# A change to a kernel

A Trainium2 kernel in raw Bass. Each change is traced through the code before it is run; then its result is given, and at the end why.

## The inputs

From the reference program:

~~~python
D_MODEL = 1024
BATCH = 1
SEQ = 512
DEPTH = 1
GRID_W = 64
CTX_LEN = 256
N_HEADS_NA = 8
HEAD_DIM_NA = 64
WIN_H = 8
WIN_W = 16
NA_QCOLS = 16
NA_KCOLS = 32
N_HEADS_MLA = 8
MLA_Q_RANK = 768
MLA_KV_RANK = 256
MLA_NOPE_DIM = 64
MLA_ROPE_DIM = 32
MLA_V_DIM = 64
D_FF = 2816
ROPE_BASE = 10000.0
RMS_EPS = 1e-6
ATTN_QBLOCK = 128
N_MOD = 9
HALF_STEP = 0.5
NA_WIDTH = N_HEADS_NA * HEAD_DIM_NA
MLA_QK_DIM = MLA_NOPE_DIM + MLA_ROPE_DIM
IN_SPLITS = (NA_WIDTH, 2 * NA_WIDTH, 3 * NA_WIDTH, 3 * NA_WIDTH + MLA_Q_RANK,
             3 * NA_WIDTH + MLA_Q_RANK + MLA_KV_RANK,
             3 * NA_WIDTH + MLA_Q_RANK + MLA_KV_RANK + MLA_ROPE_DIM)
IN_COLS = IN_SPLITS[-1] + 2 * D_MODEL
PLE_DIM = 256
ML_HEADS = 4
ML_DQK = 128
ML_DV = 256
ML_CONV = 4
ML_CHUNK = 64
SW_Q_HEADS = 16
SW_KV_HEADS = 4
SW_HEAD_DIM = 64
SW_WINDOW = 128
D_FF_2 = 4 * D_MODEL
EPS = 1e-6
ML_QK_W = ML_HEADS * ML_DQK
ML_V_W = ML_HEADS * ML_DV
SW_Q_W = SW_Q_HEADS * SW_HEAD_DIM
def setup_inputs(seed=0):
    out = dict(first_inputs(seed))
    for name, value in second_inputs(seed + 1).items():
        if name != "x":
            out[name + "_2"] = value
    return out
def setup_inputs(seed=0):
    import zlib
    import numpy as np
    out = dict(_drawn_inputs(seed))
    spreads = {}
    factors = {'norm_g': 4.601,
     'b_gate': 3.954,
     'g_q_lora': 8.0,
     'g_kv_lora': 8.0,
     'rpb': 8.0,
     'mlstm_norm_g_2': 4.099,
     'sinks_2': 36.306,
     'norm_ple_g_2': 35.088}
    for name, (base, spread) in spreads.items():
        noise = np.random.default_rng([zlib.crc32(name.encode()), seed]).standard_normal(out[name].shape)
        drawn = base * np.exp(spread * noise) if base else spread * noise
        out[name] = jnp.asarray(drawn.astype(out[name].dtype))
    for name, factor in factors.items():
        out[name] = (out[name] * factor).astype(out[name].dtype)
    return out
~~~

## The kernel

This version passes the check below. Parts that the changes do not touch are left out, as marked.

~~~python
from contextlib import ExitStack
import numpy as np
import concourse.bass as bass
from concourse import mybir
F32 = mybir.dt.float32
ALU = mybir.AluOpType
ACT = mybir.ActivationFunctionType
AX = mybir.AxisListType
P = 128
D = 1024
KC = D // P
S = 512
CTX = 256
T = S + CTX
# ... lines 15 to 18 left out
N_BLK, Q_COLS, K_COLS, WIN_W = 4, 16, 32, 16
K_START = [min(max(j * Q_COLS - WIN_W // 2, 0), GRID_W - K_COLS) for j in range(N_BLK)]
NA_HEADS, NA_D = 8, 64
ML_Q_RANK, ML_KV_RANK, NOPE, ROPE, V_D = 768, 256, 64, 32, 64
QK_D = NOPE + ROPE
# ... lines 24 to 32 left out
UNITS = [
    ("up1", FF, UNIT), ("down1", 16, 11 * P),
    ("proj", 10, UNIT), ("kr", 1, KC * QK_D), ("uq", 4, 2 * QR * QK_D), ("ukv_k", 1, NA_HEADS * KVR * NOPE),
# ... lines 36 to 45 left out
STREAM = [
# ... lines 47 to 52 left out
    ("ukv_k", "ukv_k", 0, 1, NA_HEADS * KVR * NOPE), ("ukv_v", "ukv_v", 0, 1, KVR * 512),
# ... lines 54 to 166 left out
CONST, N_CONST = _places([("ident", P), ("ones", P), ("rot", QK_D), ("cos", S), ("sin", S), ("select", 4 * P),
                          ("na_mask", N_BLK * K_COLS), ("sw_mask", 2 * P), ("causal", P)])
# ... lines 169 to 179 left out
def build(nc, xT, cB, w_ada, params, consts, weights, rpb, pT, out):
    with ExitStack() as ctx:
# ... lines 182 to 185 left out
        def view(t, at, a, b):
            return t[:, at:at + a * b].rearrange("p (a b) -> p a b", a=a)
        bank = ctx.enter_context(nc.psum_tensor("banks", [P, 8, 512], F32))
# ... lines 189 to 193 left out
        tmp_t = sb("scratch_b", 2 * T)
# ... lines 195 to 197 left out
        bias_t = sb("rpb_rows", NA_HEADS * GRID_H * BIAS_W)
        BIAS = bias_t[:, :].rearrange("p (h a w) -> p h a w", h=NA_HEADS, a=GRID_H)
# ... lines 200 to 202 left out
        stat = sb("stat", 64)
# ... lines 204 to 209 left out
        TMP = view(tmp_t, 0, 2, T)
        SCALE_ROWS = ((0, 3), (3, 6), (6, 8))
        SQ5 = view(sq_t, 0, 3, S)
        TMP5 = view(tmp_t, 0, 3, S)
        MODS = mods_t[:, :].rearrange("p (m c) -> p m c", c=2)
        COEF = coef_t[:, :].rearrange("p (g k c) -> p g k c", g=6, c=2)
        PE2 = view(p_sb, 0, 2, S)
        CS = view(bias_t, 0, 2, D)
        def context_square(k):
            return sq_t[:, k * CTX:(k + 1) * CTX] if k < 6 else tmp_t[:, S + (k - 6) * CTX:S + (k - 5) * CTX]
        ADA_HEAD = view(big, 0, 2 * KC, D)
        ADA_ROW = [bias_t[:, 2 * D:3 * D], p_sb[:, :]]
        def par(name, i=0, n=1, rows=P):
            return prm[0:rows, PARAM[name] + i:PARAM[name] + i + n]
        def con(name, i, n, rows=P):
            return cst[0:rows, CONST[name] + i:CONST[name] + i + n]
        ident, ones = con("ident", 0, P), con("ones", 0, P)
        eps = par("eps")
        HID = view(big, 0, PHASE1, T)
        HR1 = [HID, view(big, PHASE1 * T, PHASE1, T)]
        QA = view(big, 0, 4, S)
        KA = view(big, 2048, 4, T)
        V_TOKENS = [view(big, 19712, 2, S), PE2]
        CQ = view(big, 10240, QR, S)
        CKV = view(big, 13312, KVR, T)
        KR = big[:, 14848:14848 + T]
        VN = view(big, 5120, 10, 512)
        KM = view(big, 2048, NA_HEADS, T)
        OM = view(big, 8192, 4, S)
        QM = view(big, 15616, NA_HEADS, S)
        VM = view(big, 10240, 6, 512)
        NA_ROWS = view(big, 15616, 6, 512)
        NA_TURNED = view(big, 18688, 4, 512)
        NA_BIAS = view(p_sb, 0, 2, 512)
# ... lines 244 to 249 stand in the diff
        def head_of(u):
            return 2 * (u // 8) + u % 2, u // 2 % 4
        PM = view(big, 13312, 3, T)
        MR1 = view(big, 2048, KC, S)
        OUT_SQ, NB_SQ = view(big, 8192, KC, HALF), view(big, 10240, KC, HALF)
        HR = [view(big, 0, PHASE, S), view(big, 4096, PHASE, S)]
        HT = [view(big, 8192, 3, 4 * HALF), view(big, 11264, 2, 4 * HALF)]
        TH = view(big, 13312, 3, 4 * HALF)
        MERGE1_TMPS = [bias_t[:, 1536 + 256 * i:1792 + 256 * i] for i in range(6)]
        MERGE2_TMPS = [big[:, 19472 + 256 * i:19728 + 256 * i] for i in range(4)] + [bm_t[:, 0:256], bm_t[:, 256:512]]
        GATES = [sq_t[:, 0:1024], tmp_t[:, 0:1024]]
        IN_PLACE = (0, 1, 4, 5, 6, 7, 10, 11)
        SUMS_AT = {4: (big, 12288, 4), 5: (bias_t, 0, 4), 6: (big, 6144, 2), 7: (big, 10240, 2)}
        def row_sum(buffer, rows, i, p, n=1):
            if buffer in (10, 11) and i == 0:
                return rows[:, 2 * p:2 * (p + n):2, THIRDS:T]
            if buffer in IN_PLACE and i == 0:
                return rows[:, 2 * p:2 * (p + n):2, HALF:S]
            if buffer in (9, 10, 11):
                if buffer == 9:
                    t, at = (cst, 2 * P) if i == 0 else (big, 12672 + (i - 1) * 4 * THIRDS)
                else:
                    t, at = (big, 9216 + 3 * (i - 1) * THIRDS) if buffer == 10 else (big, 12672 + 2 * (i - 1) * THIRDS)
                return t[:, at + p * THIRDS:at + (p + n) * THIRDS].rearrange("p (k t) -> p k t", k=n)
            if buffer == 3:
                return (H if i < 2 else X)[:, i % 2 * 4 + p:i % 2 * 4 + p + n, S:T]
            if buffer == 8:
                if i > 1:
                    return X[:, i % 2 * 4 + p:i % 2 * 4 + p + n, S:T]
                t, at = (tmp_t, i * 4 * HALF + p * HALF) if i == 0 or p < 2 else (bm_t, (p - 2) * HALF)
# ... lines 280 to 286 left out
            elif buffer == 1 and i == 3:
                t, at = (sq_t, 2 * S) if p < 2 else (tmp_t, 2 * S)
# ... lines 289 to 295 left out
        SQA, SQB = sq_t[:, 0:2 * S], tmp_t[:, 0:2 * S]
# ... lines 297 to 327 left out
        def tmps(v):
            s = v % 2
            if v < V_FFN1:
                t = (sq_t, tmp_t)[s]
# ... lines 332 to 350 left out
        MINUS_M = [rs[:, 0:S], bm_t[:, :]]
        NUM_SQ = view(big, 19472, 2, S)
        landed = [sem(f"weights_landed_{i}") for i in range(RING)]
        unit_begun = sem("unit_begun")
        inputs_landed, rpb_landed, stored = sem("inputs_landed"), sem("rpb_landed"), sem("output_stored")
        consts_landed, gates_landed = sem("consts_landed"), sem("late_gates_landed")
        half_landed = [sem("tokens_landed_0"), sem("tokens_landed_1")]
        N_LOADS = 2
        dve_c, act_c = sem("dve_chain"), sem("act_chain")
        def stages(count, name, *signals):
            shared = {s: sem(f"{name}_{s}") for s in signals}
            return [dict(shared, base=i * KC, turn=i) for i in range(count)]
        def st(name, *signals):
            return stages(1, name, *signals)[0]
        ada = st("ada", "c_landed", "c_ctx_landed", "silu", "landed0", "landed1", "landed2", "landed3", "landed4", "pair_landed0", "pair_landed1", "done", "got")
        p_landed = sem("p_landed")
        up1 = st("up1", "done", "act", "free")
        out1 = st("sublayer", "done", "free", "sq", "sq_used")
        out1s = [dict(out1, base=i * KC) for i in range(2)]
        out2 = st("add", "done")
        n0 = st("norm_0", "sq", "sq_used", "root", "scaled", "ready")
        na, nb = (st(f"norm_{n}", "y_root", "xnew", "sq", "sq_used", "root", "scaled", "ready") for n in ("a", "b"))
        nas = [dict(na, base=i * KC, turn=i) for i in range(2)]
        na_context = dict(na, base=2 * KC, turn=2)
        nbs = [dict(nb, base=i * KC, turn=i) for i in range(2)]
        late = st("norm_late", "xnew", "sq", "sq_used", "root", "ready", "y_root")
        nmix = [dict(late, base=i * KC, turn=i, scaled_before=i * KC) for i in range(2)]
        nmlp = [dict(late, base=(2 + i) * KC, turn=2 + i, scaled_before=(2 + i) * KC) for i in range(2)]
        nple = dict(late, turn=4, scaled_before=4 * KC)
# ... lines 380 to 386 stand in the diff
        gen = st("mla_gen", "kr", "kr_roped", "q", "qc", "rot4", "rot", "q_roped", "k", "kc", "v", "vc")
        mrg1, mrg2 = stages(2, "merge", "gate", "free")
        ple = st("ple", "done", "gate", "free")
        conv = st("conv", "raw", "mixed", "ready")
        prj2 = st("proj2", "done", "act", "dve")
        gate = st("gates", "pre", "exp", "lf", "soft", "rows", "cols", "ready")
        ml = st("mlstm", "bcast", "minus_m", "diag", "e", "s", "w", "used", "acc", "num", "sq", "ssq", "total", "root", "head")
        og = st("ogate", "done", "act", "gate", "free")
        sums, sums_c, prod = sem("weight_sums"), sem("weight_sums_chain"), sem("fast_products")
        snap, c11, took = sem("first_copied"), sem("c11_taken"), sem("products_taken")
        silued, hid, hts = sem("second_gate"), sem("hidden_done"), sem("row_sums")
        first_done, first_act = sem("first_unit_done"), sem("first_unit_act")
        sq1, sq2, sq3 = (dict(sq, turn=2 * i, done_before=9 * i, added_before=5 * i)
                         for i, sq in enumerate(stages(3, "squares", "done", "added", "used")))
        SQUARES_AFTER = {1: (0,), 2: (1, 2), 3: (3, 4), 4: (5, 6), 5: (7,)}
        SQUARES_LATER = {3: (0, 1), 4: (2, 3, 4), 5: (5, 6, 7)}
        PLE_BANK = (1, 3, 4, 5)
        MIX_SUM = 7
        MIX_SQ, MIX_Y_SQ = view(big, 4096, KC, HALF), view(big, 6144, KC, HALF)
        EMB = view(cst, 2 * P, 4, S)
        EMB_BANK = (3 * (V_FFN3 % 2) + 1, 3 * (V_FFN3 % 2) + 2, 5 - 3 * (V_FFN3 % 2), 7)
        FIRST2 = (V_UP2[2] + 1) % 2
        HALVED_BANK, HALVED1_BANK = ((3 * (vs[0] % 2) + 2, 3 * (vs[1] % 2) + 2, 3 * (vs[0] % 2), 3 * (vs[0] % 2) + 1)
                                     for vs in (HALVED, HALVED1))
        def first2_bank(f, w):
            return 3 * FIRST2 + w if f == 0 else 6 + w
        def first2_rows(f):
            at = 5 * FIRST2 * HALF + f * S
            return bias_t[:, at:at + S]
# ... lines 416 to 425 left out
        def q_blocks(b):
            dst = QA[:, b, :].rearrange("p (j r c) -> p r j c", j=N_BLK, r=GRID_H)
            return dst, bank[:, Q_BANK[b], :].rearrange("p (r j c) -> p r j c", r=GRID_H, j=N_BLK)
# ... lines 429 to 432 left out
        N_WINDOW_LOADS = 2 * N_BLK * 4
# ... lines 434 to 437 left out
        def context_rows(b):
            if 4 <= b < 6:
                return VN[:, 2 * N_BLK:, (b - 4) * 256:(b - 3) * 256]
# ... lines 441 to 471 left out
        def _(sp):
# ... lines 473 to 501 left out
            for name, part, first_unit, count, floats in STREAM:
                n, whole = SEQ[name], 0
                if isinstance(first_unit, tuple):
                    for o in range(count):
                        load_pair(n + o, part, o + sum(first_unit[3:]), *first_unit[0:3])
                    continue
                unit = BASE[part] + first_unit
                if name == "kr":
                    sp.wait_ge(took, 5 * V_PROJ[2])
                    sp.wait_ge(c11, copied_upto(V_PROJ[2] - 1))
                    for j in range(N_BLK):
                        for r in range(4):
                            for c in range(2):
                                sp.dma_start(*window_values(j, r, c)).then_inc(vn_landed, 16)
# ... lines 516 to 544 left out
        def _(pe):
# ... lines 546 to 748 left out
            def transposed(at, rows):
                return nc.tensor.transpose(at, rows, ident)
            def attention(g, units, scores, pieces, turn, values, s_freed, t_banks, o_banks, per_out, together,
# ... lines 752 to 756 left out
                for i in range(units + 3):
# ... lines 758 to 763 left out
                    if 2 <= i < units + 2:
                        u = i - 2
                        pe.wait_ge(g["norm"], u + 1)
# ... lines 767 to 773 left out
                    if i >= 3 and (i - 3) % together == together - 1:
# ... lines 775 to 777 left out
                        if u % per_out == together - 1 and out >= o_banks:
                            pe.wait_ge(g["oc"], out - o_banks + 1)
                        values(u).then_inc(g["pv"], 1)
# ... lines 781 to 821 left out
            turn_over(6, tmp_t)
            pe.wait_ge(inputs_landed, 16 * N_LOADS)
            norm_sums(n0, BOTH[0:1], (6,))
            turn_over(5, tmp_t)
# ... lines 826 to 912 left out
            last.then_inc(proj["done"], 1)
            pe.wait_ge(c11, copied_upto(V_LATER - 1))
            pe.wait_ge(took, 5 * V_LATER)
            pe.wait_ge(proj["act"], 2 + contexts_upto(9))
            def lora_sums():
                pe.wait_ge(proj["act"], 2 + contexts_upto(9) + 1)
                pe.wait_ge(lora["sq_used"], QR + 2)
                nc.tensor.matmul(bank[:, 4, :], ones, SQ[:, 0, 0:S], start=True, stop=True)
                nc.tensor.matmul(bank[:, 5, 0:CTX], ones, SQ[:, 0, S:T], start=True,
                                 stop=True).then_inc(lora["sq_used"], 1)
            def na_scores(u):
                h, j = head_of(u)
                e = NA_D * (h % 2)
                b = NA_S[u % 4]
                q = QA[e:e + NA_D, h // 2, j * P:(j + 1) * P]
                return [lambda: nc.tensor.matmul(bank[:, b, 0:256].rearrange("p (r w) -> p r w", w=K_COLS), q,
                                                 grid_cols(KA[e:e + NA_D, h // 2, 0:S], K_START[j]), start=True, stop=True),
                        lambda: nc.tensor.matmul(bank[:, b, 256:512], q, KA[e:e + NA_D, h // 2, S:T], start=True,
                                                 stop=True)]
            for w in range(16 + 3):
                if w < 16:
                    if w >= 2:
                        pe.wait_ge(ana["max"], 2 * w - 2)
                    even, odd = na_scores(2 * w), na_scores(2 * w + 1)
                    even[0]()
                    odd[0]()
                    even[1]().then_inc(ana["s"], 1)
                    odd[1]().then_inc(ana["s"], 1)
                    if w == 2:
# ... lines 942 to 958 stand in the diff
                    if j == 0 and h >= 4:
                        pe.wait_ge(ana["oc"], h // 2 - 1)
                    for c in range(4):
                        for e in range(2):
                            v = VN[:, 2 * j + c if c < 2 else 6 + c, NA_D * (h + e):NA_D * (h + e + 1)]
                            last = nc.tensor.matmul(bank[NA_D * e:NA_D * (e + 1), 4 + h // 2 % 2, j * P:(j + 1) * P], v,
                                                    NA_TURNED[:, (u + e) % 4, c * P:(c + 1) * P], start=(c == 0),
                                                    stop=(c == 3))
                    last.then_inc(ana["pv"], 1)
            pe.wait_ge(ana["oc"], NA_HEADS // 2)
            pe.wait_ge(gen["rot4"], 1)
            for x, y, c in BOTH:
                last = nc.tensor.matmul(bank[NOPE:QK_D, 6 + c, 0:y - x], ADD4, KR[:, x:y], start=True, stop=True,
                                        tile_position=(0, NOPE))
            last.then_inc(gen["kr"], 1)
            def uq_columns(h, k, a, b):
                at = (h % 2 * QR + k) * QK_D
                return slot(SEQ["uq"] + h // 2, at + a, b - a)
            def uq_nope(t):
                begin(SEQ["uq"] + t)
                if t >= 2:
                    pe.wait_ge(gen["qc"], t)
                for k in range(QR):
                    if t == 0:
                        pe.wait_ge(lora["normed"], k + 1)
                    for e in range(2):
                        last = mm(bank[64 * e:64 * e + NOPE, 4 + t % 2, :], uq_columns(2 * t + e, k, 0, NOPE), CQ[:, k, :],
                                  k == 0, k == QR - 1)
                        if k == 0 and e == 0 and t % 2 == 0:
# ... lines 988 to 1020 left out
            for t in range(NA_HEADS // 2):
# ... lines 1022 to 1042 left out
            pe.wait_ge(gen["kc"], NA_HEADS // 2)
# ... lines 1044 to 1059 left out
            attention(amla, NA_HEADS * 4, mla_scores,
                      lambda u: [[PM[:, u % 3, c * P:(c + 1) * P] for c in r] for r in (range(3), range(3, 6))],
                      transposed, mla_values, amla["exp"], (4, 5), 2, 8, 2)
            pe.wait_ge(amla["oc"], NA_HEADS // 2)
# ... lines 1064 to 1217 left out
            def gate_columns():
                pe.wait_ge(asw["oc"], 8)
                pe.wait_ge(gate["rows"], 1)
                for c in range(4):
                    last = nc.tensor.transpose(bank[:, 7, c * 4:(c + 1) * 4], ROWS[0:4, 2, c * P:(c + 1) * P],
                                               con("ident", 0, 4, 4))
# ... lines 1224 to 1348 left out
        def _(act):
# ... lines 1350 to 1360 left out
            def inverse_roots(parts, sums, signal, features):
                for (a, b, _), (n, at) in zip(parts, sums):
                    last = A(rs[:, a:b], bank[:, n, at:at + b - a], ACT.Ln, bias=eps, scale=1.0 / features)
# ... lines 1364 to 1366 left out
                for a, b, _ in parts:
                    A(rs[:, a:b], rs[:, a:b], ACT.Exp, scale=-0.5).then_inc(signal, 1)
# ... lines 1369 to 1372 left out
            def norm(g, parts, shift, banks=(6, 5)):
                act.wait_ge(g["sq_used"], g["base"] + KC)
                root(g, parts, banks, g["root"], D)
                if shift is not None:
                    for k in range(KC):
                        for c, (a, b, col) in enumerate(parts):
                            act.wait_ge(g["scaled"], g["base"] + len(parts) * k + c + 1)
                            A(H[:, k, a:b], H[:, k, a:b], ACT.Identity,
                              bias=MODS[:, shift * KC + k, col:col + 1]).then_inc(g["ready"], 1)
# ... lines 1382 to 1392 left out
            def out1_rows(i, o):
# ... lines 1394 to 1398 left out
                A(H[:, o, x:y], at, ACT.Copy).then_inc(out1["free"], 1)
# ... lines 1400 to 1406 left out
            def nb_shifts(i, ks):
                x, y, col = HALVES[i]
                for k in ks:
                    act.wait_ge(nb["scaled"], KC * i + k + 1)
                    A(H[:, k, x:y], H[:, k, x:y], ACT.Identity,
                      bias=MODS[:, 6 * KC + k, col:col + 1]).then_inc(nb["ready"], 1)
            def fast_snap(v):
# ... lines 1414 to 1417 left out
                A(s1, zones(v)[0], ACT.Copy).then_inc(snap, 1)
# ... lines 1419 to 1436 left out
            def up3_units(js, i):
                if i >= 2:
                    act.wait_ge(prod, 7 * (V_DOWN3[i - 2][3] + 1))
                for j in js:
# ... lines 1441 to 1443 left out
                    A(HR[i % 2][:, 2 * (j % 4), 0:HALF], zones(v)[0], ACT.Copy).then_inc(c11, 1)
# ... lines 1445 to 1456 left out
            def fast_gate(g, v, q, biases, between=None):
# ... lines 1458 to 1461 left out
                A(GATES[q][:, 0:HALF], zones(v)[0], ACT.Sigmoid, bias=biases[0]).then_inc(c11, 1)
# ... lines 1463 to 1465 left out
                else:
                    A(GATES[q][:, HALF:S], GATES[q][:, HALF:S], ACT.Sigmoid, bias=biases[0])
                    A(GATES[q][:, S:], GATES[q][:, S:], ACT.Sigmoid, bias=biases[1]).then_inc(g["gate"], 1)
            def attention(g, units, exp_rows, pieces, turned_to, t_banks, freed, turned_first, between=None):
# ... lines 1470 to 1475 left out
                for i in range(units + 2):
# ... lines 1477 to 1480 left out
                    if i >= 2:
                        u = i - 2
                        if freed(u) > 0:
                            act.wait_ge(g["pv"], freed(u))
                        for q, width in enumerate(pieces(u)):
                            n = upto[u] + q
                            act.wait_ge(g["t"], n + 1)
                            A(turned_to(u, q, width), bank[:, t_banks[n % len(t_banks)], 0:width],
                              ACT.Copy).then_inc(g["tc"], 1)
# ... lines 1490 to 1503 left out
            def opening_shifts(c, ks):
                a, b, col = BOTH[c]
                for k in ks:
                    act.wait_ge(n0["scaled"], c * KC + k + 1)
                    act.wait_ge(ada["got"], (KC + 1) * c + k + 2)
                    A(H[:, k, a:b], H[:, k, a:b], ACT.Identity, bias=MODS[:, k, col:col + 1]).then_inc(n0["ready"], 1)
# ... lines 1510 to 1554 left out
            for m, v in enumerate(V_DOWN1[0]):
                fast_snap(v)
                act.wait_ge(prod, 7 * v + 5)
                A(Y1F[:, 2 * m, :], zones(v)[0], ACT.Copy).then_inc(c11, 1)
# ... lines 1559 to 1565 left out
            for m, v in enumerate(HALVED1):
                act.wait_ge(prod, halved_product("first", m, HALVED1))
                act.wait_ge(took, halved_taken("c21", m - 2, HALVED1) if m >= 2 else 5 * (v - 1))
                A(tmps(v)[0], zones(v)[0], ACT.Copy).then_inc(snap, 1)
# ... lines 1570 to 1582 left out
            norm(nas[0], HALVES[0:1], 3, (NA_SUM,))
# ... lines 1584 to 1589 left out
            norm(nas[1], HALVES[1:2], 3, (5,))
            norm_squares(na_context, CONTEXT)
            norm(na_context, CONTEXT, 3, (5,))
            for b in (0, 2):
                act.wait_ge(proj["done"], b + 1)
                A(*q_blocks(b), ACT.Copy, scale=NA_D ** -0.5).then_inc(proj["act"], 1)
            for b in PROJ_FAST:
                v = V_PROJ[b]
                if with_context(b):
                    act.wait_ge(proj["done"], 4 + contexts_upto(b))
                    A(context_rows(b), bank[:, 6 + v % 2, :].rearrange("p (k t) -> p k t", k=2),
                      ACT.Copy).then_inc(proj["act"], 1)
                fast_snap(v)
                act.wait_ge(prod, 7 * v + 5)
                A(proj_part(b, 0, 0), like(proj_part(b, 0, 0), zones(v)[0]), ACT.Copy).then_inc(c11, 1)
                if b in (4, 5):
                    for k in range(3 * (b - 4), 3 * (b - 4) + 3):
                        if k == 0:
                            act.wait_ge(took, 5 * (V_PROJ[8] + 1))
                        if k >= 2:
                            act.wait_ge(lora["sq_used"], k - 1)
                        A(LORA_SQ[:, k % 2, :], CQ[:, k, :], ACT.Square).then_inc(lora["sq"], 1)
                if b == 2:
                    act.wait_ge(lora["sq_used"], QR + 1)
                    root(lora, LAT, (LORA_BANK,), lora["root"], ML_Q_RANK)
            act.wait_ge(proj["done"], 4 + contexts_upto(9) + 1)
            A(KR[:, 0:S], bank[:, KR_AT, :], ACT.Copy)
            A(KR[:, S:T], bank[:, KR_AT + 1, 0:CTX], ACT.Copy).then_inc(proj["act"], 1)
            act.wait_ge(took, 5 * V_LATER)
            act.wait_ge(c11, copied_upto(V_LATER - 1))
            for k in range(KVR):
# ... lines 1621 to 1627 stand in the diff
                    root(lora, BOTH, (4, 5), lora["root"], ML_KV_RANK)
                if i < NA_HEADS * N_BLK:
# ... lines 1630 to 1640 stand in the diff
            A(KR[NOPE:QK_D, S:T], bank[NOPE:QK_D, 7, 0:CTX], ACT.Copy).then_inc(proj["act"], 1)
            for i in range(6):
                act.wait_ge(gen["q"], i + 1)
                if i % 3 == 2:
                    A(Q_ROPE[:, i // 3, :], bank[:, 6, :], ACT.Copy, scale=QK_D ** -0.5).then_inc(gen["qc"], 1)
                    continue
                t = 2 * (i // 3) + i % 3
                for e in range(2):
                    last = A(QM[0:NOPE, 2 * t + e, :], bank[64 * e:64 * e + NOPE, 4 + t % 2, :], ACT.Copy,
                             scale=QK_D ** -0.5)
                last.then_inc(gen["qc"], 1)
            for t in range(NA_HEADS // 2):
                act.wait_ge(gen["k"], t + 1)
                for e in range(2):
                    A(KM[0:NOPE, 2 * t + e, 0:S], bank[64 * e:64 * e + NOPE, 2 * (t % 2), :], ACT.Copy)
                    last = A(KM[0:NOPE, 2 * t + e, S:T], bank[64 * e:64 * e + NOPE, 2 * (t % 2) + 1, 0:CTX], ACT.Copy)
                last.then_inc(gen["kc"], 1)
            def mla_exp(u, upto):
                if u >= 3:
                    act.wait_ge(amla["t"], upto[u - 2])
                s = u % 2
                A(PM[:, u % 3, :], bank[:, 2 * s:2 * s + 2, :].rearrange("p a b -> p (a b)")[:, 0:T], ACT.Exp,
                  bias=stat_col(u, 0), accum_out=stat_col(u, 2)).then_inc(amla["exp"], 1)
            attention(amla, NA_HEADS * 4, mla_exp, lambda u: [384, 384],
                      lambda u, q, w: mla_turned(u)[:, q * w:(q + 1) * w], (4, 5), lambda u: u // 2 - 1, True)
            act.wait_ge(amla["pv"], NA_HEADS * 2)
            for o in range(4):
                for q in (0, 1):
                    fast_gate(mrg1, V_MERGE1["gate", q, o], q, tuple(par("b_gate", q * KC + 2 * o + m) for m in range(2)))
# ... lines 1670 to 1698 left out
            for m, v in enumerate(V_DOWN2[0]):
                fast_snap(v)
                act.wait_ge(prod, 7 * v + 5)
                A(Y1[:, 2 * m, :], zones(v)[0], ACT.Copy).then_inc(c11, 1)
# ... lines 1703 to 1719 left out
            for m, v in enumerate(HALVED):
                act.wait_ge(prod, halved_product("first", m))
                act.wait_ge(took, halved_taken("c21", m - 2) if m >= 2 else 5 * (v - 1))
                A(tmps(v)[0], zones(v)[0], ACT.Copy).then_inc(snap, 1)
# ... lines 1724 to 1738 left out
            norm(nmix[0], HALVES[0:1], None, (MIX_SUM,))
# ... lines 1740 to 1744 left out
            norm(nmix[1], HALVES[1:2], None, (MIX_SUM,))
# ... lines 1746 to 1750 left out
            for q in range(4):
                last = A(KS[64 * (q // 2):64 * (q // 2) + 64, q % 2, :],
                         bank[64 * (q % 2):64 * (q % 2) + 64, PROJ2_BANK[0], :], ACT.Copy, scale=SW_D ** -0.5)
            last.then_inc(prj2["act"], 1)
            act.wait_ge(prj2["done"], 3)
            A(VS[:, 0:2, :], bank[:, PROJ2_BANK[2], :].rearrange("p (t n) -> p t n", t=2),
              ACT.Copy).then_inc(prj2["act"], 1)
            for m, v in enumerate(V_VM):
                fast_snap(v)
                act.wait_ge(prod, 7 * v + 5)
                A(value_rows(m, 0, 0), like(value_rows(m, 0, 0), zones(v)[0]), ACT.Copy).then_inc(c11, 1)
            for m, v in enumerate(V_QSW):
                fast_snap(v)
                act.wait_ge(prod, 7 * v + 5)
                A(QS[:, 2 * m, 0:HALF], zones(v)[0], ACT.Copy).then_inc(c11, 1)
            def sw_exp(u, upto):
                s, lo = u % 3, (P if u % 4 == 0 else 0)
                for e in range(2):
                    p = SQ5[:, s, e * 256 + lo:(e + 1) * 256]
                    A(p, p, ACT.Exp, bias=stat_col(u, e), scale=-1.0,
                      accum_out=stat_col(u, 2 + e))
                A(stat_col(u, 6, 2), stat_col(u, 4, 2), ACT.Exp).then_inc(asw["biased"], 1)
            def og_rows(b):
                act.wait_ge(og["done"], b + 1)
                A(OG[b], bank[:, OG_BANK[b], :], ACT.Copy).then_inc(og["act"], 1)
# ... lines 1776 to 1781 left out
            A(ROWS[0:4, 5, :], ROWS[0:4, 5, :], ACT.Exp, scale=-1.0).then_inc(gate["exp"], 1)
            act.wait_ge(gate["exp"], 1)
            A(ROWS[0:4, 5, :], ROWS[0:4, 5, :], ACT.Ln, bias=con("ones", 0, 1, 4)).then_inc(gate["soft"], 1)
            def minus_maxima(h):
                act.wait_ge(ml["bcast"], 2 * h + 1)
                A(MINUS_M[h % 2], bank[:, 0, :], ACT.Copy, scale=-1.0).then_inc(ml["minus_m"], 1)
            def decays(h, c):
                act.wait_ge(ml["diag"], 4 * h + c + 1)
                if c < 3:
                    A(SQ5[:, c % 2, P:S - c * P], MINUS_M[h % 2][:, (c + 1) * P:S], ACT.Exp, bias=ACOL[:, c, h:h + 1])
                A(SQ5[:, c % 2, 0:P], SQ5[:, c % 2, 0:P], ACT.Exp, bias=ACOL[:, c, h:h + 1]).then_inc(ml["e"], 1)
# ... lines 1793 to 1800 left out
            for h in range(X_HEADS):
# ... lines 1802 to 1804 left out
                A(SQ5[:, 2, :], bank[:, 1, :], ACT.Exp, scale=-1.0)
# ... lines 1806 to 1819 left out
                A(SQ5[:, 2, :], SQ5[:, 2, :], ACT.Ln, scale=1.0 / X_DV).then_inc(act_c, 1)
                roots[0] += 1
                act.wait_ge(act_c, roots[0])
                A(SQ5[:, 2, :], SQ5[:, 2, :], ACT.Exp, scale=-0.5).then_inc(ml["root"], 1)
# ... lines 1824 to 1844 left out
            def embedded(o):
                act.wait_ge(ple["done"], o + 1)
                A(EMB[:, o, :], bank[:, EMB_BANK[o], :], ACT.Copy).then_inc(ple["gate"], 1)
# ... lines 1848 to 1898 left out
        def _(dve):
# ... lines 1900 to 1909 left out
            def norm(g, parts, scale, shifted):
                dve.wait_ge(g["root"], g["turn"] + len(parts))
                for k in range(KC):
                    for a, b, col in parts:
                        V.scalar_tensor_tensor(H[:, k, a:b], X[:, k, a:b], scale(k, col), rs[:, a:b], ALU.mult,
# ... lines 1915 to 2158 left out
            def scaled(g, i, ks, scale, signal):
                x, y, col = HALVES[i]
                dve.wait_ge(g["root"], g["turn"] + 1)
                for k in ks:
                    V.scalar_tensor_tensor(H[:, k, x:y], X[:, k, x:y], scale(k, col), rs[:, x:y], ALU.mult,
# ... lines 2164 to 2188 left out
            def stat_col(u, i, n=1):
                return stat[:, 16 * (u % 4) + i:16 * (u % 4) + i + n]
            def attention(g, units, maxima, normalise, per_out, together, take):
                for i in range(units + 4):
                    u = i - 4
                    if u >= 0 and u % per_out == per_out - 1:
                        dve.wait_ge(g["pv"], (u + 1) // together)
                        take(u // per_out).then_inc(g["oc"], 1)
# ... lines 2197 to 2237 left out
            mark(V.memset(tmp_t[:, 0:S], 1.0))
# ... lines 2239 to 2323 left out
            norm(nas[0], HALVES[0:1], modulated(SCALE2), True)
# ... lines 2325 to 2331 left out
            norm(nas[1], HALVES[1:2], modulated(SCALE2), True)
# ... lines 2333 to 2339 left out
            norm(na_context, CONTEXT, modulated(SCALE2), True)
# ... lines 2341 to 2349 left out
                fast_c21(v, proj_part(b, 1, 0))
                fast_c12(v, proj_part(b, 0, 1))
                if b in (4, 5):
                    for k in range(3 * (b - 4), 3 * (b - 4) + 3):
                        dve.wait_ge(lora["sq"], k + 1)
                        if k == 0:
                            V.tensor_copy(LORA_SUM, LORA_SQ[:, 0, :]).then_inc(lora["sq_used"], 1)
                        else:
                            dve.wait_ge(lora["sq_used"], k)
                            V.tensor_tensor(LORA_SUM, LORA_SUM, LORA_SQ[:, k % 2, :], ALU.add).then_inc(lora["sq_used"], 1)
                if b == 3:
                    dve.wait_ge(lora["root"], 1)
                    for k in range(QR):
                        V.scalar_tensor_tensor(CQ[:, k, :], CQ[:, k, :], par("g_q", k), rs[:, 0:S], ALU.mult,
                                               ALU.mult).then_inc(lora["normed"], 1)
            def na_maxima(u):
                dve.wait_ge(ana["s"], u + 1)
                dve.wait_ge(ana["bias"], u + 1)
                if u >= 6:
                    dve.wait_ge(ana["t"], u - 5)
                V.tensor_tensor_reduce(NA_ROWS[:, u % 6, :], bank[:, NA_S[u % 4], :], NA_BIAS[:, u % 2, :], -1.0, -BIG_NEG,
                                       ALU.add, ALU.min, stat_col(u, 0)).then_inc(ana["max"], 1)
            def na_take(w):
                dst = QA[:, w, :].rearrange("p (r j c) -> p j r c", r=GRID_H, j=N_BLK)
                src = bank[:, 4 + w % 2, :].rearrange("p (j r c) -> p j r c", j=N_BLK, r=GRID_H)
                return V.tensor_copy(dst, src)
            def na_turned(u):
                if u >= 4:
                    dve.wait_ge(ana["pv"], u // 2 - 1)
# ... lines 2379 to 2388 stand in the diff
                    dve.wait_ge(ana["pv"], 4 * w + 4)
                    na_take(w).then_inc(ana["oc"], 1)
                if i < NA_HEADS * N_BLK:
                    na_maxima(i)
# ... lines 2393 to 2402 stand in the diff
                    if i == 11:
                        last.then_inc(gen["rot4"], 1)
            dve.wait_ge(lora["root"], 3)
            for k in range(KVR):
                V.scalar_tensor_tensor(CKV[:, k, :], CKV[:, k, :], par("g_kv", k), rs[:, :], ALU.mult,
                                       ALU.mult).then_inc(lora["normed"], 1)
            dve.wait_ge(lora["normed"], QR + KVR)
            dve.wait_ge(gen["kr"], 2)
            part = slice(NOPE, QK_D)
            mark(V.tensor_tensor(TMP[part, 1, 0:S], bank[part, 3, :], cst[part, CONST["sin"]:CONST["sin"] + S], ALU.mult))
            link(V.tensor_tensor(KR[part, 0:S], KR[part, 0:S], cst[part, CONST["cos"]:CONST["cos"] + S], ALU.mult))
            link(V.tensor_tensor(KR[part, 0:S], KR[part, 0:S], TMP[part, 1, 0:S], ALU.add))
            for h in range(NA_HEADS):
                last = V.tensor_copy(KM[NOPE:QK_D, h, :], KR[NOPE:QK_D, :])
                if h < NA_HEADS - 1:
                    mark(last)
            last.then_inc(gen["kr_roped"], 1)
            link(V.memset(ROT4, 0.0))
            for g in range(4):
                at = slice(ROPE * g, ROPE * (g + 1))
                last = V.tensor_copy(ROT4[at, at], cst[NOPE:QK_D, CONST["rot"] + NOPE:CONST["rot"] + QK_D])
            last.then_inc(gen["rot4"], 1)
            for g in range(4):
                at = slice(ROPE * g, ROPE * (g + 1))
                V.tensor_copy(COS4[at, :], cst[NOPE:QK_D, CONST["cos"]:CONST["cos"] + S])
                last = V.tensor_copy(SIN4[at, :], cst[NOPE:QK_D, CONST["sin"]:CONST["sin"] + S])
            link(last)
            for r in range(2):
                dve.wait_ge(gen["rot"], r + 1)
# ... lines 2432 to 2443 left out
            def mla_maxima(u):
                s = u % 2
                V.tensor_reduce(stat_col(u, 0), bank[:, 2 * s:2 * s + 2, :].rearrange("p a b -> p (a b)")[:, 0:T],
                                AX.X, ALU.max, negate=True).then_inc(amla["max"], 1)
            def mla_normalise(u):
                dve.wait_ge(amla["exp"], u + 1)
                link(V.reciprocal(stat_col(u, 3), stat_col(u, 2)))
                V.tensor_scalar(PM[:, u % 3, :], PM[:, u % 3, :], stat_col(u, 3), None, ALU.mult).then_inc(amla["norm"], 1)
            attention(amla, NA_HEADS * 4, mla_maxima, mla_normalise, 8, 2,
# ... lines 2453 to 2490 left out
            norm(nmix[0], HALVES[0:1], plain("mix_g"), False)
# ... lines 2492 to 2495 left out
            norm(nmix[1], HALVES[1:2], plain("mix_g"), False)
# ... lines 2497 to 2529 left out
            def sw_maxima(u):
# ... lines 2531 to 2533 left out
                for e in range(2):
                    ins = V.tensor_tensor_reduce(SQ5[:, u % 3, e * 256 + lo:(e + 1) * 256], bank[:, 2 * s + e, lo:256],
                                                 con("sw_mask", lo, 256 - lo), -1.0,
                                                 nsink[:, 2 * pair + e:2 * pair + e + 1], ALU.add, ALU.min,
                                                 stat_col(u, e))
# ... lines 2539 to 2541 left out
                V.tensor_tensor(stat_col(u, 4, 2), par("sinks", 2 * pair, 2), stat_col(u, 0, 2),
# ... lines 2543 to 2554 left out
            def sw_normalise(u):
                lo = P if u % 4 == 0 else 0
                dve.wait_ge(asw["biased"], u + 1)
                link(V.tensor_tensor(stat_col(u, 10, 2), stat_col(u, 2, 2), stat_col(u, 6, 2), ALU.add))
                link(V.reciprocal(stat_col(u, 10, 2), stat_col(u, 10, 2)))
                for e in range(2):
                    p = SQ5[:, u % 3, e * 256 + lo:(e + 1) * 256]
                    ins = V.tensor_scalar(p, p, stat_col(u, 10 + e), None, ALU.mult)
                    if e == 0:
                        mark(ins)
                ins.then_inc(asw["norm"], 1)
# ... lines 2566 to 2583 left out
            def ml_diagonal(h, c):
# ... lines 2585 to 2588 left out
                V.tensor_tensor(SQ5[:, c % 2, 0:P], MINUS_M[h % 2][:, c * P:(c + 1) * P], con("causal", 0, P),
                                ALU.add).then_inc(ml["diag"], 1)
# ... lines 2591 to 2660 left out
            norm(nple, LAT, plain("ple_g"), False)
# ... lines 2662 to 2675 left out
        def _(pool):
# ... lines 2677 to 2680 left out
            def weight_sums(v):
# ... lines 2682 to 2690 left out
                T = nc.gpsimd.tensor_tensor
# ... lines 2692 to 2700 left out
                pool.wait_ge(sums_c, 2 * v + 1)
                T(w[1], a22, w[2], ALU.subtract).then_inc(sums_c, 1)
                pool.wait_ge(sums_c, 2 * v + 2)
                T(w[3], a12, w[1], ALU.subtract).then_inc(sums, 1)
            pool.wait_ge(ada["landed4"], 16)
            ada_row(0)
            pool.wait_ge(n0["sq"], 2 * KC)
            F = nc.gpsimd.tensor_tensor
            F(sq_t[:, 0:S], sq_t[:, 0:S], tmp_t[:, S:2 * S], ALU.add).then_inc(n0["sq"], 1)
            F(sq_t[:, S:2 * S], sq_t[:, S:2 * S], sq_t[:, 2 * S:3 * S], ALU.add).then_inc(n0["sq"], 1)
            pool.wait_ge(n0["sq"], 2 * KC + 2)
            F(sq_t[:, 0:S], sq_t[:, 0:S], sq_t[:, S:2 * S], ALU.add).then_inc(n0["sq"], 1)
            pool.wait_ge(n0["scaled"], 2 * KC)
            for v in range(V_FFN1):
                weight_sums(v)
                if v == 0:
                    ada_row(1)
                for r in ROWS_OF[v]:
                    ada_row(r)
            pool.wait_ge(ada["done"], 2 * N_MOD * KC)
            pool.dma_start(bias_t[:, :], rpb).then_inc(rpb_landed, 16)
            pool.wait_ge(sq1["added"], sq1["added_before"] + 5)
            pool.wait_ge(prod, 7 * V_FFN1)
            weight_sums(V_FFN1)
            pool.wait_ge(na["xnew"], 2 * KC)
            for v in range(V_FFN1 + 1, V_LATER):
                weight_sums(v)
            pool.wait_ge(inputs_landed, 16 * N_LOADS)
            pool.wait_ge(rpb_landed, 16)
# ... lines 2730 to 2736 stand in the diff
                at = K_START[j] - Q_COLS * j + Q_COLS
                nc.gpsimd.tensor_tensor(NA_BIAS[:, u % 2, 0:256].rearrange("p (a k) -> p a k", a=8),
                                        BIAS[:, h, :, at:at + K_COLS], con("na_mask", j * K_COLS, K_COLS).unsqueeze(1)
                                        .to_broadcast([P, GRID_H, K_COLS]), ALU.add).then_inc(ana["bias"], 1)
            pool.wait_ge(ana["oc"], NA_HEADS // 2)
            weight_sums(V_LATER)
            pool.wait_ge(amla["oc"], NA_HEADS // 2)
            for v in range(V_LATER + 1, V_BEFORE2):
                if v == V_FFN2:
                    pool.wait_ge(nb["xnew"], 2 * KC)
                weight_sums(v)
            pool.wait_ge(ml["used"], 4 * X_HEADS)
            for v in range(V_BEFORE2, V_FFN3):
                weight_sums(v)
            pool.wait_ge(mrg2["free"], 8)
            pool.dma_start(PE2, pT).then_inc(p_landed, 16)
            for v in range(V_FFN3, V_END):
                weight_sums(v)
def _tiles(w, cols=P):
    k, n = w.shape
    return w.reshape(k // P, P, n // cols, cols).transpose(2, 1, 0, 3)
def _cols(v):
    return v.reshape(-1, P).T
def _weights(i):
    out = np.zeros((N_UNITS, P, UNIT), np.float32)
    def put(name, units):
        units = units.reshape(units.shape[0], P, -1)
        out[BASE[name]:BASE[name] + len(units), :, 0:units.shape[2]] = units
    def paired(w):
# ... lines 2766 to 2776 left out
    ukv = i["w_ukv"][0].reshape(ML_KV_RANK, NA_HEADS, 2, 64)
# ... lines 2778 to 2780 left out
    def with_branches(g, a, b):
        both = [np.concatenate([g[q * KC:(q + 1) * KC], _tiles(w)], 2) for q, w in ((0, a), (1, b))]
        return np.stack(both, 1).reshape(2 * KC, P, -1)
# ... lines 2784 to 2822 left out
def _consts():
# ... lines 2824 to 2826 left out
    put("ident", np.eye(P))
# ... lines 2828 to 2848 left out
    for j in range(N_BLK):
# ... lines 2850 to 2857 left out
def _rpb_rows(rpb):
    pad = np.pad(rpb, ((0, 0), (0, 0), (Q_COLS, Q_COLS + 1)))
    out = np.zeros((GRID_H, Q_COLS, NA_HEADS, GRID_H, BIAS_W), np.float32)
# ... lines 2861 to 2886 left out
~~~

## The check

Each version is built for the chip and then run in the instruction-level simulator with its race detector on. The run must end, and the outputs must be finite and agree with the reference within bounds. A version can fail by a data race, a semaphore race, a deadlock, NaN or inf, wrong values, a read of memory that it has not written, or a refusal by the build. The simulator fills memory that was never written with NaN and refuses most reads of bytes that still belong to an earlier tile. The race detector takes semaphore waits and drains, with what follows from them, as order. Queue order serves between TensorE's matmuls and transposes, except in the row-tile case below; on another engine it does not order a compute instruction's write after an earlier compute instruction's read, whatever the distance. It also counts as data races, when nothing orders them, two engines on one PSUM bank and 32-partition quadrant, reads included; two matmuls from different row tiles of one tiling mode into one bank and quadrant; and two Pool instructions in which different Q7 cores both read or both write the same 16 partitions, the cores being counted from each operand's start partition. A wait on an engine's compute instruction covers its earlier compute instructions. Most reads of SBUF or PSUM bytes last written under another tensor's name are refused, padding included.

## Change 1, to the kernel above

~~~diff
--- before.py
+++ after.py
@@ -244,6 +244,7 @@
         LORA_SQ, LORA_SUM, LORA_BANK = view(big, 13312, 2, S), big[:, 14336:14336 + S], 6 + V_PROJ[2] % 2
         COS4, SIN4 = big[:, 8192:8704], big[:, 8704:9216]
         Q_ROPE = view(big, 9216, 2, S)
+        NA_INVERSE = view(tmp_t, 0, 4, P)
         ROT4, ADD4 = bm_t[:, 0:P], bm_t[:, P:P + ROPE]
         def mla_turned(u):
             return (tmp_t if u % 4 < 2 else bias_t)[:, u % 2 * T:(u % 2 + 1) * T]
@@ -380,7 +381,7 @@
         nfin = [dict(late, base=(4 + i) * KC, turn=5 + i, scaled_before=(5 + i) * KC) for i in range(2)]
         proj = st("proj", "done", "act", "dve")
         vn_landed = sem("window_values_landed")
-        ana = st("att_na", "s", "bias", "max", "exp", "inverse", "norm", "t", "tc", "pv", "oc")
+        ana = st("att_na", "s", "bias", "max", "exp", "inverse", "diag", "t", "turned_even", "turned_odd", "pv", "oc")
         amla = st("att_mla", "s", "max", "exp", "norm", "t", "tc", "pv", "oc")
         asw = st("att_sw", "s", "biased", "max", "norm", "t", "tc", "pv", "oc")
         lora = st("lora", "sq", "sq_used", "root", "normed")
@@ -942,17 +943,19 @@
                         lora_sums()
                 if 2 <= w < 16 + 2:
                     for u in (2 * w - 4, 2 * w - 3):
-                        pe.wait_ge(ana["norm"], u + 1)
+                        pe.wait_ge(ana["diag"], u + 1)
                         if u >= 2:
-                            pe.wait_ge(ana["tc"], u - 1)
+                            pe.wait_ge(ana["turned_odd" if u % 2 else "turned_even"], u // 2)
                         for c in range(4):
-                            last = nc.tensor.transpose(bank[:, 2 + u % 2, c * P:(c + 1) * P],
-                                                       NA_ROWS[:, u % 6, c * P:(c + 1) * P], ident)
+                            last = nc.tensor.matmul(bank[:, 2 + u % 2, c * P:(c + 1) * P],
+                                                    NA_ROWS[:, u % 6, c * P:(c + 1) * P], NA_INVERSE[:, u % 4, :],
+                                                    start=True, stop=True)
                         last.then_inc(ana["t"], 1)
                 if w >= 3:
                     u = 2 * w - 6
                     h, j = head_of(u)
-                    pe.wait_ge(ana["tc"], u + 2)
+                    pe.wait_ge(ana["turned_even"], u // 2 + 1)
+                    pe.wait_ge(ana["turned_odd"], u // 2 + 1)
                     if w == 3:
                         pe.wait_ge(lora["root"], 3)
                         pe.wait_ge(vn_landed, 16 * N_WINDOW_LOADS)
@@ -1621,7 +1624,8 @@
                 A(SQ[:, k, :], CKV[:, k, :], ACT.Square).then_inc(lora["sq"], 1)
             def stat_col(u, i, n=1):
                 return stat[:, 16 * (u % 4) + i:16 * (u % 4) + i + n]
-            for i in range(NA_HEADS * N_BLK + 1):
+            act.wait_ge(vn_landed, 16 * N_WINDOW_LOADS)
+            for i in range(NA_HEADS * N_BLK + 3):
                 if i == 5:
                     act.wait_ge(lora["sq_used"], QR + 3)
                     act.wait_ge(lora["normed"], QR)
@@ -1630,11 +1634,12 @@
                     act.wait_ge(ana["max"], i + 1)
                     A(NA_ROWS[:, i % 6, :], NA_ROWS[:, i % 6, :], ACT.Exp, bias=stat_col(i, 0), scale=-1.0,
                       accum_out=stat_col(i, 2)).then_inc(ana["exp"], 1)
-                if i >= 1:
-                    u = i - 1
-                    act.wait_ge(ana["inverse"], u + 1)
-                    A(NA_ROWS[:, u % 6, :], NA_ROWS[:, u % 6, :], ACT.Copy,
-                      scale=stat_col(u, 3)).then_inc(ana["norm"], 1)
+                if i % 2 == 1 and i >= 5:
+                    u = i - 4
+                    if u >= 4:
+                        act.wait_ge(ana["pv"], u // 2 - 1)
+                    act.wait_ge(ana["t"], u + 1)
+                    A(NA_TURNED[:, u % 4, :], bank[:, 3, :], ACT.Copy).then_inc(ana["turned_odd"], 1)
             act.wait_ge(ana["oc"], NA_HEADS // 2)
             act.wait_ge(gen["kr"], 1)
             A(KR[NOPE:QK_D, 0:S], bank[NOPE:QK_D, 6, :], ACT.Copy)
@@ -2379,10 +2384,13 @@
                 if u == 0:
                     dve.wait_ge(vn_landed, 16 * N_WINDOW_LOADS)
                 dve.wait_ge(ana["t"], u + 1)
-                V.tensor_copy(NA_TURNED[:, u % 4, :], bank[:, 2 + u % 2, :]).then_inc(ana["tc"], 1)
-            def na_inverse(u):
-                dve.wait_ge(ana["exp"], u + 1)
-                V.reciprocal(stat_col(u, 3), stat_col(u, 2)).then_inc(ana["inverse"], 1)
+                V.tensor_copy(NA_TURNED[:, u % 4, :], bank[:, 2, :]).then_inc(ana["turned_even"], 1)
+            def na_inverse(w):
+                dve.wait_ge(ana["exp"], 2 * w + 2)
+                if w >= 2:
+                    dve.wait_ge(ana["diag"], 2 * w - 2)
+                both = stat[:, 32 * (w % 2):32 * (w % 2) + 32].rearrange("p (u i) -> p u i", u=2)
+                V.reciprocal(both[:, :, 3:4], both[:, :, 2:3]).then_inc(ana["inverse"], 1)
             for i in range(NA_HEADS * N_BLK + 8):
                 if i >= 14 and (i - 14) % 8 == 0:
                     w = (i - 14) // 8
@@ -2393,10 +2401,10 @@
                 if i == 1:
                     dve.wait_ge(lora["sq"], QR + KVR)
                     V.tensor_tensor(SQ[:, 0, :], SQ[:, 0, :], SQ[:, 1, :], ALU.add).then_inc(lora["sq_used"], 1)
-                if 4 <= i < NA_HEADS * N_BLK + 4:
-                    na_turned(i - 4)
-                if 1 <= i <= NA_HEADS * N_BLK:
-                    na_inverse(i - 1)
+                if i % 2 == 0 and 2 <= i <= NA_HEADS * N_BLK:
+                    na_inverse(i // 2 - 1)
+                if i % 2 == 1 and 5 <= i < NA_HEADS * N_BLK + 5:
+                    na_turned(i - 5)
                 if 8 <= i < 12:
                     at = slice(ROPE * (i - 8), ROPE * (i - 7))
                     last = V.tensor_copy(ADD4[at, :], ident[at, at])
@@ -2730,7 +2738,18 @@
             pool.wait_ge(consts_landed, 16)
             pool.wait_ge(vn_landed, 16 * N_WINDOW_LOADS)
             nc.gpsimd.memset(NA_BIAS[:, :, 256:512], 0.0)
-            for u in range(NA_HEADS * N_BLK):
+            def inverse_diagonal(u):
+                pool.wait_ge(ana["inverse"], u // 2 + 1)
+                if u >= 4:
+                    pool.wait_ge(ana["t"], u - 3)
+                nc.gpsimd.tensor_tensor(NA_INVERSE[:, u % 4, :], ident, stat[:, 16 * (u % 4) + 3:16 * (u % 4) + 4]
+                                        .to_broadcast([P, P]), ALU.mult).then_inc(ana["diag"], 1)
+            for u in range(NA_HEADS * N_BLK + 2):
+                if u >= 3 and u % 2 == 1:
+                    inverse_diagonal(u - 3)
+                    inverse_diagonal(u - 2)
+                if u >= NA_HEADS * N_BLK:
+                    continue
                 h, j = head_of(u)
                 if u >= 2:
                     pool.wait_ge(ana["max"], u - 1)
~~~

### Trace

1. The hunks, in order.
 - Views: `NA_INVERSE = view(tmp_t, 0, 4, P)`, columns 0 to 511 of `tmp_t`.
 - Semaphores of `ana`: `norm` and `tc` go; `diag`, `turned_even` and `turned_odd` come.
 - PE: the transpose of `NA_ROWS` becomes a matmul against `NA_INVERSE[:, u % 4, :]` into bank `2 + u % 2`. Its waits are now on `diag` and on the two turned semaphores, and the values step waits on both of them.
 - ACT: a `vn_landed` wait is added, the loop runs `range(NA_HEADS * N_BLK + 3)`, the normalising copy goes, and an odd-unit copy of bank 3 comes.
 - DVE: `na_turned` reads bank 2 only, and `na_inverse(w)` takes a pair of units. The calls move to new values of `i`.
 - Pool: `inverse_diagonal` builds `NA_INVERSE`, and the loop grows by 2.

2. New name `NA_INVERSE`. Who last used `tmp_t[:, 0:512]`? Pool's first write waits `inverse` >= 1. That DVE reciprocal waits `exp` >= 2, which follows `max`, which follows `s` on PE. A wait on an engine's compute instruction covers its earlier compute instructions, so the earlier DVE, ACT and PE uses lie before the write. `TMP[part, 1, 0:S]` in the later rope step is columns 768 to 1279 and does not touch it. The tensor is unchanged, `tmp_t`.

3. The arithmetic. The matmul gives out[i, j] = sum over p of rows[p, i] * inverse[p, j]. With a diagonal inverse that is rows[j, i] / sum[j], the normalised transpose. Four outputs of 128 columns fill one bank, and each is a whole group with `start=True, stop=True`. The Trainium skill's PSUM page says a `first_mm` clears written bits and not data, so the four pieces do not destroy one another.

4. Operand rules. Pool's `tensor_tensor` has both inputs and its output in SBUF, so it does not touch PSUM. The `[P, 1]` column is broadcast along the free dimension only. The reciprocal's `both[:, :, 3:4]` addresses columns 16 apart within a partition. For w = 0 these are columns 3 and 19, which are `stat_col(0, 3)` and `stat_col(1, 3)`; for w = 1 they are 35 and 51. All agree with `16 * (u % 4) + 3`.

5. Reuse of `stat` column 3. `na_inverse(2)` overwrites units 0 and 1 after `diag` >= 2, when Pool has read both. Column 2 of slot 0 is rewritten by exp(4), which waits `max` >= 5. DVE issued that max after `na_inverse(0)` at i = 2, so the read is covered. Column 0 is rewritten by max(4) after `na_inverse(0)` had waited `exp` >= 2. These orders hold.

6. `NA_INVERSE` and `NA_ROWS` slots. Diagonal 4 waits `t` >= 1, so the matmul of unit 0 has read slot 0. max(6) waits `t` >= 1 before it rewrites row slot 0. PE reads rows after `diag`, which follows `inverse` and therefore the exps of both units in the pair. The removed `norm` wait is thus replaced.

7. Banks 2 and 3. PE for u = 3 waits `turned_odd` >= 1, the copy of unit 1; for u = 4 it waits `turned_even` >= 2, the copies of units 0 and 2. For `NA_TURNED`, ACT u = 5 and DVE u = 4 each wait `pv` >= 1, the pair holding units 0 and 1. No two engines are left loose on a bank here.

8. Progress, first trips. Pool u = 3 needs `inverse` >= 1, issued by DVE at i = 2 after max(2), whose bias Pool produced at u = 2. Diagonals 0 and 1 follow. PE w = 2 then needs `max` >= 2 and `diag` >= 2, and signals `t` = 2. ACT i = 5 does the root, exp(5), then the odd copy of unit 1 with `t` >= 2. DVE i = 5 copies unit 0. PE w = 3 then finds `turned_even` >= 1 and `turned_odd` >= 1. No cycle appears.

9. Middle trip. Pool U = 15 builds diagonals 12 and 13 with `inverse` >= 7, from DVE i = 14. Before that `na_take(0)` waits `pv` >= 4, reached by PE at w = 6, which needs `diag` >= 10, `turned_even` of unit 6 (DVE i = 11) and `turned_odd` of unit 7 (ACT i = 11). All of these come before DVE i = 14, so the middle runs.

10. Last trips, counted per loop.
 - Pool runs u to 33; at 33 it makes diagonals 30 and 31, so `diag` reaches 32.
 - DVE `na_inverse` at i = 32 is index 15, the sixteenth pair.
 - DVE `na_turned` takes odd i from 5 to 35, which gives u = 0, 2, ..., 30: sixteen increments of `turned_even`.
 - ACT runs `range(35)`, so i ends at 34. `if i % 2 == 1 and i >= 5` admits 5, 7, ..., 33, and `u = i - 4` gives 1, 3, ..., 29. That is fifteen increments of `turned_odd`.

11. Is unit 31 copied elsewhere? It would need i = 35 on ACT, outside the loop. DVE's `na_turned` reads `bank[:, 2, :]` for even units only and signals `turned_even`. The diff introduces `turned_odd`, and its only increment is the one ACT line.

12. Who needs the sixteenth? PE at w = 18 has u = 30 and executes `pe.wait_ge(ana["turned_odd"], u // 2 + 1)`, that is >= 16. The value stops at 15. The earlier transposing wait for u = 31 asks only `u // 2` = 15 and passes, so PE reaches w = 18 and stops there. The last `pv` never comes. DVE at i = 38 waits `pv` >= 16 before `na_take(3)`, so `oc` stays at 3. ACT, having left its loop, waits `oc` >= 4, as do PE and Pool. Every engine of the stage stands.

13. Weighing. The orders of steps 2 and 5 to 7 close, and no operand fault showed. The missing last odd copy is certain on every schedule, and no alternative increment can meet the wait. The expected result is a hang at the end of the neighbourhood attention, before its last output is taken.

Verdict before the run: it deadlocks (chance of passing: 3 in 100).

### Result

The version deadlocked.

~~~text
DeadlockException: Deadlock detected!
simulate(): machine quiescent with 40 timeline(s) still parked — deadlock:
  core 0 I-12862: parked on SemWait { wait: SyncWait { sync_type: semaphore, id: 173, ant_name: Some("att_na_pv"), wait_mode: sem_ge_imm, wait_value: Some(16), wait_reg: None }, receive_overhead_ns: 7 }
  core 0 I-16966: parked on SemWait { wait: SyncWait { sync_type: semaphore, id: 174, ant_name: Some("att_na_oc"), wait_mode: sem_ge_imm, wait_value: Some(4), wait_reg: None }, receive_overhead_ns: 8 }
  core 0 I-202: parked on SemWait { wait: SyncWait { sync_type: semaphore, id: 104, ant_name: Some("unit_begun"), wait_mode: sem_ge_imm, wait_value: Some(50), wait_reg: None }, receive_overhead_ns: 0 }
  core 0 I-2911: parked on SemWait { wait: SyncWait { sync_type: semaphore, id: 172, ant_name: Some("att_na_turned_odd"), wait_mode: sem_ge_imm, wait_value: Some(16), wait_reg: None }, receive_overhead_ns: 29 }
[cut]
~~~

## Trying a fix

Steps 10 to 12 found this. The message's att_na_turned_odd >= 16 is PE's wait for unit 31; att_na_pv >= 16 and att_na_oc >= 4 follow from it. The ACT loop bound must admit i = 35, keeping the odd copies on ACT.

~~~diff
--- before.py
+++ after.py
@@ -1626,5 +1626,5 @@
                 return stat[:, 16 * (u % 4) + i:16 * (u % 4) + i + n]
             act.wait_ge(vn_landed, 16 * N_WINDOW_LOADS)
-            for i in range(NA_HEADS * N_BLK + 3):
+            for i in range(NA_HEADS * N_BLK + 4):
                 if i == 5:
                     act.wait_ge(lora["sq_used"], QR + 3)
~~~

With range(36) the odd branch runs for 5 to 35, so ACT copies units 1 to 31 and makes sixteen increments. The new copy waits pv >= 14 and t >= 32, both reached before PE needs it at w = 18. The exp branch stays guarded by i < 32. The remaining risk is a race in left-out users of tmp_t, or a later fault that the hang hid; the printed orders close, so passing is likely. Chance of passing: 88 in 100.

The patched version passed the check.

The run confirms that one more ACT trip lets the stage and the rest of the program end with outputs within bounds; the patched version was not run on a chip. The patch cures the fault: it supplies the copy of unit 31 and adds no wait beyond the two that this copy makes. It gives up no part of the change, and the printed lines show no other loop that needs the same mend.

## Why change 1 failed

The deciding rule comes from the code: increments must reach the awaited value. Before the change, the DVE `na_turned` copied all 32 units within its longer loop and met the wait for `tc`, while the ACT bound had only to reach the last normalising copy. A chip would hang too; the Trainium skill's page on debugging hangs lists unsatisfiable semaphore waits among the causes (not run).

The trace in hindsight. The trace's forecast of a hang was right, and steps 10 to 12 decided it.

Step 12 has one clause that is false for PE, "as do PE and Pool": Pool ends its loop and waits for `oc`, but PE does not reach its `oc` wait, since it is parked inside its own loop.

Step 2 rests partly on left-out lines for the earlier uses of `tmp_t`. The patched version, which differs only in the loop bound, settles for the simulator the doubts about that buffer, the `stat` columns and the two banks; it settles nothing about the chip.

To carry over. When a copy is split between two engines' software-pipelined loops, count each semaphore's increments at the last trip, from the loop bound, parity test and offset, and compare with the last value awaited.
